# FFN output projection: the second residual gate moved into the weights for one column half, and a split final row tile

A Trainium2 kernel in Tile, reviewed for correctness before it was run.

## The reference

~~~python
import jax, jax.numpy as jnp
from jax import lax
import numpy as np
D_MODEL = 1024
BATCH = 1
SEQ = 512
DEPTH = 1
CHUNK = 64
SUB_CHUNK = 16
HG_DK = 128
HG_HEADS = D_MODEL // HG_DK
HG_DV = D_MODEL // HG_HEADS
HG_FD = HG_HEADS * HG_DK
HG_DI = HG_HEADS * HG_DV
LB_TAIL_LOGIT = 2.0
GM_BLOCK = 128
GM_WIDTH = D_MODEL
GM_GROUPS = 8
GM_CG = GM_WIDTH // GM_GROUPS
D_FF = -(-8 * D_MODEL // (3 * 256)) * 256
IN_WIDTH = 2 * HG_FD + 2 * HG_DI + 2 * GM_WIDTH + 2 * D_MODEL
IN_SPLITS = (HG_FD, 2 * HG_FD, 2 * HG_FD + HG_DI, 2 * HG_FD + 2 * HG_DI,
             2 * HG_FD + 2 * HG_DI + GM_WIDTH, 2 * HG_FD + 2 * HG_DI + 2 * GM_WIDTH,
             2 * HG_FD + 2 * HG_DI + 2 * GM_WIDTH + D_MODEL)
DEEPNORM_ALPHA = (2.0 * DEPTH) ** 0.25
DEEPNORM_BETA = (8.0 * DEPTH) ** -0.25
LN_EPS = 1e-5
RMS_EPS = 1e-6
kernel_name = "hybrid_hgrn2_gmlp_deepnorm_adaln_block"
def _layer_norm(x):
    x = x.astype(jnp.float32)
    xc = x - jnp.mean(x, axis=-1, keepdims=True)
    return xc * lax.rsqrt(jnp.mean(xc * xc, axis=-1, keepdims=True) + LN_EPS)
def _to_chunks(t, heads):
    b, s, _ = t.shape
    return t.reshape(b, s // CHUNK, CHUNK, heads, -1).transpose(0, 3, 1, 2, 4)
def hgrn2_mixer(zq, zf, zi, zg, lower_bound, norm_w):
    b_, s_, _ = zq.shape
    n_sub = CHUNK // SUB_CHUNK
    f = lower_bound + (1.0 - lower_bound) * jax.nn.sigmoid(zf.astype(jnp.float32))
    q = _to_chunks(jax.nn.silu(zq.astype(jnp.float32)), HG_HEADS)
    k = _to_chunks(1.0 - f, HG_HEADS)
    log_f = _to_chunks(jnp.log(f), HG_HEADS)
    v = _to_chunks(zi.astype(jnp.float32), HG_HEADS)
    cum = jnp.cumsum(log_f, axis=3)
    cum_last = cum[:, :, :, -1:, :]
    u_chunk = jnp.einsum('bhnlk,bhnlv->bhnkv', k * jnp.exp(cum_last - cum), v)
    decay = jnp.exp(cum_last[:, :, :, 0, :])
    def step(state, inp):
        dec, upd = inp
        return dec[..., None] * state + upd, state
    state0 = jnp.zeros((b_, HG_HEADS, HG_DK, HG_DV), jnp.float32)
    _, s_prev = lax.scan(step, state0, (jnp.moveaxis(decay, 2, 0), jnp.moveaxis(u_chunk, 2, 0)))
    s_prev = jnp.moveaxis(s_prev, 0, 2)
    o_inter = jnp.einsum('bhnlk,bhnkv->bhnlv', q * jnp.exp(cum), s_prev)
    shp = q.shape[:3] + (n_sub, SUB_CHUNK, HG_DK)
    ref = (cum - log_f)[:, :, :, ::SUB_CHUNK, :]
    q_sub = q.reshape(shp) * jnp.exp(cum.reshape(shp) - ref[:, :, :, :, None, :])
    key_pos = jnp.arange(CHUNK)
    sub_idx = jnp.arange(n_sub)
    key_ok = key_pos[None, :] < (sub_idx[:, None] + 1) * SUB_CHUNK
    expo = ref[:, :, :, :, None, :] - cum[:, :, :, None, :, :]
    k_sub = k[:, :, :, None] * jnp.exp(jnp.where(key_ok[:, :, None], expo, -jnp.inf))
    scores = jnp.einsum('bhnimk,bhnisk->bhnims', q_sub, k_sub)
    q_pos = sub_idx[:, None] * SUB_CHUNK + jnp.arange(SUB_CHUNK)[None, :]
    causal = key_pos[None, None, :] <= q_pos[:, :, None]
    scores = jnp.where(causal, scores, 0.0)
    o_intra = jnp.einsum('bhnims,bhnsv->bhnimv', scores, v).reshape(o_inter.shape)
    o = (o_inter + o_intra).transpose(0, 2, 3, 1, 4).reshape(b_, s_, HG_HEADS, HG_DV)
    o = o * lax.rsqrt(jnp.mean(o * o, axis=-1, keepdims=True) + RMS_EPS) * norm_w
    gate = jax.nn.silu(zg.astype(jnp.float32)).reshape(b_, s_, HG_HEADS, HG_DV)
    return (o * gate).reshape(b_, s_, HG_DI)
def gmlp_mixer(zu, zv, ln_w, ln_b, w_s, b_s):
    b_, s_, _ = zu.shape
    u = jax.nn.gelu(zu.astype(jnp.float32), approximate=False)
    v = jax.nn.gelu(zv.astype(jnp.float32), approximate=False)
    v = _layer_norm(v) * ln_w + ln_b
    v = v.reshape(b_, s_ // GM_BLOCK, GM_BLOCK, GM_GROUPS, GM_CG)
    pos = jnp.arange(GM_BLOCK) // CHUNK
    mask = pos[:, None] >= pos[None, :]
    w = jnp.where(mask[None], w_s, 0.0)
    sv = jnp.einsum('gts,bnsgc->bntgc', w, v) + b_s.T[None, None, :, :, None]
    return u * sv.reshape(b_, s_, GM_WIDTH)
def setup_inputs(seed: int = 0) -> dict:
    key = jax.random.key(seed)
    ks = jax.random.split(key, 24)
    def nrm(k, shape, scale):
        return jax.random.normal(k, shape, jnp.float32) * scale
    L = DEPTH
    return {
        "x": nrm(ks[0], (BATCH, SEQ, D_MODEL), 1.0),
        "c": nrm(ks[1], (BATCH, D_MODEL), 1.0),
        "w_ada": nrm(ks[2], (L, D_MODEL, 6 * D_MODEL), D_MODEL ** -0.5),
        "b_ada": nrm(ks[3], (L, 6 * D_MODEL), 0.01),
        "w_in": nrm(ks[4], (L, D_MODEL, IN_WIDTH), D_MODEL ** -0.5),
        "b_gate": nrm(ks[5], (L, 2, D_MODEL), 0.01),
        "hgrn_lb_logits": nrm(ks[6], (L + 1, HG_FD), 0.1).at[L].add(LB_TAIL_LOGIT),
        "hgrn_norm_w": 1.0 + nrm(ks[7], (L, HG_DV), 0.02),
        "w_proj_a": nrm(ks[8], (L, HG_DI, D_MODEL), HG_DI ** -0.5),
        "gmlp_ln_w": 1.0 + nrm(ks[9], (L, GM_WIDTH), 0.02),
        "gmlp_ln_b": nrm(ks[10], (L, GM_WIDTH), 0.02),
        "gmlp_ws": nrm(ks[11], (L, GM_GROUPS, GM_BLOCK, GM_BLOCK), GM_BLOCK ** -0.5),
        "gmlp_bs": 1.0 + nrm(ks[12], (L, GM_GROUPS, GM_BLOCK), 0.1),
        "w_proj_b": nrm(ks[13], (L, GM_WIDTH, D_MODEL), GM_WIDTH ** -0.5),
        "w_out": nrm(ks[14], (L, D_MODEL, D_MODEL), DEEPNORM_BETA * D_MODEL ** -0.5),
        "ln1_w": 1.0 + nrm(ks[15], (L, D_MODEL), 0.02),
        "ln1_b": nrm(ks[16], (L, D_MODEL), 0.02),
        "w_ffn_in": nrm(ks[17], (L, D_MODEL, 2 * D_FF), D_MODEL ** -0.5),
        "w_ffn_out": nrm(ks[18], (L, D_FF, D_MODEL), DEEPNORM_BETA * D_FF ** -0.5),
        "ln2_w": 1.0 + nrm(ks[19], (L, D_MODEL), 0.02),
        "ln2_b": nrm(ks[20], (L, D_MODEL), 0.02),
    }
def reference(x, c, w_ada, b_ada, w_in, b_gate, hgrn_lb_logits, hgrn_norm_w, w_proj_a,
              gmlp_ln_w, gmlp_ln_b, gmlp_ws, gmlp_bs, w_proj_b, w_out, ln1_w, ln1_b,
              w_ffn_in, w_ffn_out, ln2_w, ln2_b):
    lower_bounds = jnp.cumsum(jax.nn.softmax(hgrn_lb_logits.astype(jnp.float32), axis=0), axis=0)
    h = x.astype(jnp.float32)
    cond = jax.nn.silu(c.astype(jnp.float32))
    for l in range(DEPTH):
        mod = cond @ w_ada[l] + b_ada[l]
        sh1, sc1, g1, sh2, sc2, g2 = [m[:, None, :] for m in jnp.split(mod, 6, axis=-1)]
        u = _layer_norm(h) * (1.0 + sc1) + sh1
        z = u @ w_in[l]
        zq, zf, zi, zg, zu, zv, zga, zgb = jnp.split(z, IN_SPLITS, axis=-1)
        y_a = hgrn2_mixer(zq, zf, zi, zg, lower_bounds[l], hgrn_norm_w[l]) @ w_proj_a[l]
        y_b = gmlp_mixer(zu, zv, gmlp_ln_w[l], gmlp_ln_b[l], gmlp_ws[l], gmlp_bs[l]) @ w_proj_b[l]
        gate_a = jax.nn.sigmoid(zga + b_gate[l, 0])
        gate_b = jax.nn.sigmoid(zgb + b_gate[l, 1])
        mix = (gate_a * y_a + gate_b * y_b) @ w_out[l]
        h = _layer_norm(DEEPNORM_ALPHA * h + g1 * mix) * ln1_w[l] + ln1_b[l]
        u2 = _layer_norm(h) * (1.0 + sc2) + sh2
        a, bb = jnp.split(u2 @ w_ffn_in[l], 2, axis=-1)
        ffn = (jax.nn.silu(a) * bb) @ w_ffn_out[l]
        h = _layer_norm(DEEPNORM_ALPHA * h + g2 * ffn) * ln2_w[l] + ln2_b[l]
    return h.astype(x.dtype)
_first_inputs = setup_inputs
def setup_inputs(seed=0):
    import zlib
    import numpy as np
    out = dict(_first_inputs(seed))
    spreads = {}
    factors = {'b_ada': 6.447,
     'b_gate': 8.0,
     'hgrn_norm_w': 8.0,
     'gmlp_ln_w': 8.0,
     'gmlp_ln_b': 8.0,
     'gmlp_bs': 3.77,
     'ln1_w': 2.794,
     'ln1_b': 2.771,
     'ln2_w': 2.826,
     'ln2_b': 2.949}
    for name, (base, spread) in spreads.items():
        noise = np.random.default_rng([zlib.crc32(name.encode()), seed]).standard_normal(out[name].shape)
        drawn = base * np.exp(spread * noise) if base else spread * noise
        out[name] = __import__('jax').numpy.asarray(drawn.astype(out[name].dtype))
    for name, factor in factors.items():
        out[name] = (out[name] * factor).astype(out[name].dtype)
    return out
_narrow_inputs = setup_inputs
def setup_inputs(seed=0):
    out = dict(_narrow_inputs(seed))
    wider = {'hgrn_norm_w': 5.21,
     'gmlp_ln_w': 5.87,
     'gmlp_ln_b': 5.86,
     'ln1_w': 3.2,
     'ln1_b': 3.23,
     'ln2_w': 3.1,
     'ln2_b': 3.18}
    for name, times in wider.items():
        mean = out[name].mean()
        out[name] = (mean + times * (out[name] - mean)).astype(out[name].dtype)
    return out
_drawn_inputs = setup_inputs
def setup_inputs(seed=0):
    import zlib
    import numpy as np
    out = dict(_drawn_inputs(seed))
    spreads = {}
    factors = {}
    for name, (base, spread) in spreads.items():
        noise = np.random.default_rng([zlib.crc32(name.encode()), seed]).standard_normal(out[name].shape)
        drawn = base * np.exp(spread * noise) if base else spread * noise
        out[name] = __import__('jax').numpy.asarray(drawn.astype(out[name].dtype))
    for name, factor in factors.items():
        out[name] = (out[name] * factor).astype(out[name].dtype)
    return out
~~~

## The kernel before

This version passed the check below.

Parts that the change does not touch are left out, as marked.

~~~python
from contextlib import ExitStack
import concourse.bass as bass
import concourse.tile as tile
from concourse import mybir
from concourse.masks import make_identity
F32 = mybir.dt.float32
F32R = mybir.dt.float32r
U8 = mybir.dt.uint8
AF = mybir.ActivationFunctionType
OP = mybir.AluOpType
AX = mybir.AxisListType
PSUM = bass.MemoryType.PSUM
P = 128
T = 512
NT = T // P
D = 1024
KT = D // P
NH = 8
DFF = 2816
NF = DFF // P
ALPHA = 2.0 ** 0.25
LN_EPS = 1e-5
RMS_EPS = 1e-6
LNEXP = "natural_log_exp_and_others"
SUBS = [(0, 16), (16, 32), (48, 48), (96, 64)]
SK = 160
def f32(ap):
    return ap.bitcast(F32)
class Big:
# ... lines 30 to 32 left out
    def add(self, pool, n, dtype, name, tag):
        for _ in range(n // 4):
            self.u.append(pool.tile([P, 4, 512], dtype, name=f"{name}{len(self.u)}", tag=tag))
    def __getitem__(self, j):
        return self.u[j // 4][:, j % 4, :]
def body(ctx, tc, x, c, w_ada, b_ada, w_in, b_gate, lb_logits, norm_w, w_proj_a, g_ln_w, g_ln_b,
         g_ws, g_bs, w_proj_b, w_out, ln1_w, ln1_b, w_ffn_in, w_ffn_out, ln2_w, ln2_b, out):
    nc = tc.nc
    x, out = x[0], out[0]
    w_ada, b_ada, w_in, b_gate, norm_w = w_ada[0], b_ada[0], w_in[0], b_gate[0], norm_w[0]
    w_proj_a, g_ln_w, g_ln_b, g_ws, g_bs = w_proj_a[0], g_ln_w[0], g_ln_b[0], g_ws[0], g_bs[0]
    w_proj_b, w_out, ln1_w, ln1_b = w_proj_b[0], w_out[0], ln1_w[0], ln1_b[0]
    w_ffn_in, w_ffn_out, ln2_w, ln2_b = w_ffn_in[0], w_ffn_out[0], ln2_w[0], ln2_b[0]
    V, A, G, PE = nc.vector, nc.scalar, nc.gpsimd, nc.tensor
    cst = ctx.enter_context(tc.tile_pool(name="cst", bufs=1))
    st4 = ctx.enter_context(tc.tile_pool(name="st4", bufs=1))
    sm = ctx.enter_context(tc.tile_pool(name="sm", bufs=4))
    wp = ctx.enter_context(tc.tile_pool(name="wp", bufs=2))
    ua = ctx.enter_context(tc.tile_pool(name="ua", bufs=12))
    es_t = ExitStack()
    tmp = {"s2": es_t.enter_context(tc.tile_pool(name="st2", bufs=3)), "s4": es_t.enter_context(tc.tile_pool(name="sr", bufs=1)),
           "ada": ("adaacc", "adalo")}
    acc = ctx.enter_context(tc.tile_pool(name="acc", bufs=4, space=PSUM))
    side = ctx.enter_context(tc.tile_pool(name="side", bufs=4, space=PSUM))
    ctx.enter_context(tc.manual_schedule(engines={mybir.EngineType.PE, mybir.EngineType.SP}))
    def acc_ps():
        return acc.tile([P, 512], F32, name="acc")
    def side_ps():
        return side.tile([P, 512], F32, name="sps")
    def s2(name="s2"):
        return tmp["s2"].tile([P, 512], F32, name=name, tag="s2")
    def s4(shape, name):
        return tmp["s4"].tile(shape, F32, name=name, tag="s4")
    def ada_tile(name, dtype, i):
        if tmp["ada"] is None:
            return tmp["s2"].tile([P, 512], dtype, name=name, tag="s2")
        return tmp["s4"].tile([P, 512], dtype, name=name, tag=tmp["ada"][i], bufs=2 - i)
# ... lines 70 to 74 left out
    def later(n, fn):
        queued[0] += 1
        pending.append((clock[0] + n, queued[0], fn))
    def tick():
        clock[0] += 1
        run_due()
    def run_due(everything=False):
        while True:
            due = [e for e in pending if everything or e[0] <= clock[0]]
            if not due:
                return
            e = min(due, key=lambda e: e[:2])
            pending.remove(e)
            e[2]()
    class Block:
        def __init__(self, srcs, nk=8, ncol=256, pool=None, gate=None):
            self.srcs, self.nk, self.ncol, self.pool, self.gate = srcs, nk, ncol, pool, gate
            self.raw = self.hl = None
        def view(self, t):
            return t[:, 0:self.nk * self.ncol].rearrange("p (k c) -> p k c", k=self.nk)
        def load(self, nk=None):
            if self.raw is not None:
                return
            self.raw = self.view(wp.tile([P, 2048], F32, name="raw", tag="raw"))
            o = 0
            for s in self.srcs:
                n = s.shape[1]
                for k in range(0, self.nk, nk or self.nk):
                    m = nk or self.nk
                    nc.sync.dma_start(self.raw[:, k:k + m, o:o + n], s[k * P:(k + m) * P, :].rearrange("(k p) c -> p k c", p=P))
                o += n
        def split_part(self, k, n, eng=V):
            if self.hl is None:
                self.load()
                if self.pool is None:
                    self.hl = [self.view(wp.tile([P, 2048], F32R, name=m, tag=m)) for m in ("whi", "wlo")]
                else:
                    self.hl = [self.view(p.tile([P, 2048], F32R, name="wu", tag="u")) for p in self.pool()]
            hi, lo = self.hl
            if self.gate is not None:
                V.tensor_tensor(self.raw[:, k:k + n, :], self.raw[:, k:k + n, :],
                                self.gate()[:, None, :].to_broadcast([P, n, self.ncol]), OP.mult)
            A.activation(hi[:, k:k + n, :], self.raw[:, k:k + n, :], AF.Copy)
            eng.tensor_tensor(lo[:, k:k + n, :], self.raw[:, k:k + n, :], f32(hi[:, k:k + n, :]), OP.subtract)
# ... lines 119 to 123 left out
    class Factor:
# ... lines 125 to 127 left out
        LOADS = {1: "11", 5: "12", 2: "21", 6: "22"}
        SUMS = {5: ("11", "12"), 6: ("11", "22"), 7: ("12", "22"), 4: ("21", "11")}
        WHERE = {1: "11", 5: "11", 2: "21", 6: "11", 7: "12", 4: "21", 3: "22"}
        def load(self):
            q = self.LOADS.get(self.n)
            if q is None or q in self.w["raw"]:
                return
            t = (wp.tile([P, 2048], F32, name="raw", tag="raw") if q[1] == "1" else
                 ua.tile([P, 2048], F32, name="rawq", tag="u")).rearrange("p (k c) -> p k c", k=4)
            self.w["raw"][q] = t
            k, c = (int(i) - 1 for i in q)
            nc.sync.dma_start(t, self.w["src"][k * 512:(k + 1) * 512, c * 512:(c + 1) * 512].rearrange("(k p) c -> p k c", p=P))
        def split(self):
            if self.hl is not None:
                return
            self.load()
            raw = self.w["raw"]
            self.hl = [wp.tile([P, 2048], F32R, name=m, tag=m).rearrange("p (k c) -> p k c", k=4) for m in ("whi", "wlo")]
            src = raw[self.WHERE[self.n]]
            for k in (0, 2):
                ks = slice(k, k + 2)
                if self.n in self.SUMS:
                    a, b = self.SUMS[self.n]
                    V.tensor_tensor(raw[a][:, ks], raw[a][:, ks], raw[b][:, ks], OP.add)
                split_act(src[:, ks], self.hl[0][:, ks], self.hl[1][:, ks])
    FACTORS = (1, 2, 5, 6, 7, 4, 3)
    def factors(wd):
        w = {"src": wd, "raw": {}}
        return [Factor(w, n) for n in FACTORS]
    blocks = []
    bpos = [0]
    def get(lag=1):
        n = bpos[0]
        bpos[0] += 1
        blocks[n].split()
        def ahead():
            if n + 1 < len(blocks):
                blocks[n + 1].split()
            if n + 2 < len(blocks):
                blocks[n + 2].load()
        later(lag, ahead) if lag else ahead()
        return blocks[n].hl
    def mm3(ps, ah, al, bh, bl, start, stop):
        PE.matmul(ps, ah, bh, start=start, stop=False)
        PE.matmul(ps, ah, bl, start=False, stop=False)
        PE.matmul(ps, al, bh, start=False, stop=stop)
    def gemm_w(ps, w, cl, ah, al, t0=0, t1=T):
        for k in range(KT):
            mm3(ps[:, t0:t1], w[0][:, k, cl], w[1][:, k, cl], ah[k][:, t0:t1], al[k][:, t0:t1], k == 0, k == KT - 1)
            if k % 4 == 3:
                tick()
    def gemm_t(ps, w, tt, ah, al, k0=0, k1=KT):
        s = slice(tt * P, tt * P + P)
        for k in range(k0, k1):
            mm3(ps, ah[k][:, s], al[k][:, s], w[k // 4][0][:, k % 4, :], w[k // 4][1][:, k % 4, :], k == 0, k == KT - 1)
            if k % 4 == 3:
                tick()
    SEC = {n: i * D for i, n in enumerate(["q", "f", "i", "g", "u", "v", "ga", "gb"])}
    NL = 6
    def wcols(wd, c0, n):
        return wd[:, c0:c0 + n]
    for k in range(0, KT, 2):
        blocks.append(Block([w_in[k * P:(k + 2) * P, SEC["u"]:SEC["u"] + NL * P]], 2, NL * P))
    blocks.append(Block([wcols(w_in, SEC["u"] + NL * P, 256)]))
    blocks += factors(wcols(w_in, SEC["v"], D))
    blocks += [Block([wcols(w_in, SEC["gb"] + q * 256, 256)]) for q in range(4)]
    blocks += [Block([wcols(w_proj_b, q * 256, 256)]) for q in range(4)]
    blocks += factors(wcols(w_in, SEC["i"], D))
    fqg = [wcols(w_in, SEC[s] + h * P, P) for h in range(NH) for s in "fqg"]
    blocks += [Block(fqg[2 * i:2 * i + 2]) for i in range(12)]
    blocks += [Block([wcols(w_in, SEC["ga"] + q * 256, 256)]) for q in range(4)]
    blocks += [Block([wcols(w_proj_a, q * 256, 256)]) for q in range(4)]
    blocks += [Block([w_out[q % 2 * 512:(q % 2 + 1) * 512, q // 2 * 512:(q // 2 + 1) * 512]], 4, 512,
                     gate=lambda q=q: gate1[:, q // 2 * 512:(q // 2 + 1) * 512],
                     pool=(None if q == 1 else (lambda: (ub, ua)) if q == 3 else (lambda: (ub, ub)))) for q in range(4)]
    KB = [(0, 4), (4, 4), (8, 4), (20, 2), (12, 4), (16, 4)]
    ident = cst.tile([P, P], F32, name="ident")
    make_identity(nc, ident)
    one = s2("one")[:, 0:P]
    V.memset(one, 1.0)
    ones_r = cst.tile([P, P], F32R, name="ones")
    V.tensor_copy(ones_r, one)
    ones = f32(ones_r)
    mhalf = cst.tile([P, 4], F32, name="mhalf")
    V.memset(mhalf, -0.5)
    cond = cst.tile([P, 8], F32, name="cond")
    nc.scalar.dma_start(cond, c[0].rearrange("(a p) -> p a", p=P))
    A.activation(cond, cond, AF.Silu)
    par = cst.tile([P, P], F32, name="par")
    bmod = cst.tile([P, 8, 2], F32, name="bmod")
    bmod2 = cst.tile([P, 8, 2], F32, name="bmod2")
    mod1 = cst.tile([P, 8, 2], F32, name="mod1")
    mod2 = cst.tile([P, 8, 2], F32, name="mod2")
    hbg = cst.tile([P, 17], F32, name="hbg")
    hnw = hbg[:, 16:17]
    prow = s2("prow")[:, 0:P]
    V.memset(prow, 0.0)
    R_ADA, R_BG, R_LB, R_NW = 0, 48, 64, 80
# ... lines 226 to 229 left out
    xt = [ua.tile([P, 2, D], F32, name=f"x{i}", tag="u") for i in range(2)]
# ... lines 231 to 236 left out
    def ln_stats(xa):
        st = sm.tile([P, 2, 6], F32, name="bst")
        for i in range(2):
            V.bn_stats(st[:, i, :], xa[:, i * 512:(i + 1) * 512])
        return ln_fin(st)[1]
    def ln_fin(st):
        mv = sm.tile([P, 2], F32, name="mv")
        V.bn_aggr(mv, st)
        rn = sm.tile([P, 2], F32, name="rn")
# ... lines 246 to 254 left out
    def ada_load(src):
        ua = ada_pool[0]
        n = src.shape[1]
        raw = []
        for h in range(2):
            r = ua.tile([P, 4, 512], F32, name="ada", tag="u")
            for i in range(n):
                nc.sync.dma_start(r[:, :, i * 512 // n:(i + 1) * 512 // n],
                                  src[512 * h:512 * h + 512, i, :].rearrange("(k p) c -> p k c", p=P))
            raw.append(r)
        return raw
    def ada_acc(src, run=True):
        raw = ada_load(src)
        a = ada_tile("adaacc", F32, 0)
        def step(k, act=None):
# ... lines 270 to 272 left out
            elif k:
                V.scalar_tensor_tensor(a, r, cond[:, k:k + 1], a, op0=OP.mult, op1=OP.add)
            else:
                V.tensor_scalar(a, r, cond[:, k:k + 1], None, op0=OP.mult)
        if not run:
# ... lines 278 to 280 left out
        return a, None
    def ada_cols(k, m, b, s0, run=True):
        src = w_ada[:, s0 * D:(s0 + 2) * D].rearrange("r (s c) -> r s c", s=2)[:, :, k * P:(k + 2) * P]
        a, step = ada_acc(src, run)
        def fin(parts=None, b=b, js=(0, 1)):
            ps = side_ps().rearrange("p (o c) -> p o c", c=P)
            parts = parts or [a]
            for o, (j, i) in enumerate((j, i) for j in js for i in range(2)):
                for n, s in enumerate(parts):
                    PE.matmul(ps[:, o, :], s[:, i * 256 + j * P:i * 256 + (j + 1) * P], ones, start=n == 0, stop=n == len(parts) - 1)
            ks = slice(k + js[0], k + js[-1] + 1)
            V.tensor_tensor(m[:, ks, :], ps[:, 0:2 * len(js), 0].rearrange("p (k s) -> p k s", s=2), b[:, ks, :], OP.add)
        return fin if run else (fin, step)
    def ada_row(s0, q, g):
        a, _ = ada_acc(w_ada[:, s0 * D + q * 512:s0 * D + (q + 1) * 512].rearrange("r (s c) -> r s c", s=1))
# ... lines 296 to 298 left out
        def fin():
            ps = side_ps()
            PE.matmul(ps, ones_r, hi, start=True, stop=False)
            PE.matmul(ps, ones_r, lo, start=False, stop=True)
            V.tensor_tensor(g[:, q * 512:(q + 1) * 512], g[:, q * 512:(q + 1) * 512], ps, OP.add)
        return fin
# ... lines 305 to 311 left out
    ub = es_b.enter_context(tc.tile_pool(name="ub", bufs=5))
    gu = Big(ub, 8, F32, "gu", "u")
    lacc = [acc_ps() if j < 4 else side_ps() for j in range(NL)]
    tps = {}
    def warm(n):
        for _ in range(n):
            PE.matmul(lacc[NL - 1][:, 0:P], ones, ones, start=True, stop=True)
    def x_transpose(k, idle=()):
        tps[k] = side_ps()
        for tt in range(NT):
            if idle:
                warm(idle[tt])
            PE.transpose(tps[k][:, tt * P:(tt + 1) * P], xtile(tt)[:, k * P:(k + 1) * P], ident)
    def modulate(k):
        uf = s2("uf")
        A.activation(uf, tps[k], AF.Identity, bias=mod1[:, k, 0:1], scale=mod1[:, k, 1:2])
        A.activation(uh[k], uf, AF.Copy)
        V.tensor_tensor(ul[k], uf, f32(uh[k]), OP.subtract)
    def lead(k, w, half):
        js = [(lacc[j], slice(j * P, (j + 1) * P)) for j in range(half * NL // 2, (half + 1) * NL // 2)]
        wh, wl = w[0][:, k % 2, :], w[1][:, k % 2, :]
        for ps, cl in js:
            PE.matmul(ps, wh[:, cl], uh[k], start=k == 0, stop=False)
            PE.matmul(ps, wl[:, cl], uh[k], start=False, stop=False)
        for ps, cl in js:
            PE.matmul(ps, wh[:, cl], ul[k], start=False, stop=k == KT - 1)
    with tc.manual_schedule(engines={mybir.EngineType.DVE, mybir.EngineType.Activation, mybir.EngineType.Pool}):
        sts, mvs, rns = {}, {}, {}
        def x_stats(tt):
            sts[tt] = sm.tile([P, 2, 6], F32, name="bst")
            mvs[tt] = sm.tile([P, 2], F32, name="mv")
            rns[tt] = sm.tile([P, 2], F32, name="rn")
            for i in range(2):
                V.bn_stats(sts[tt][:, i, :], xtile(tt)[:, i * 512:(i + 1) * 512])
            V.bn_aggr(mvs[tt], sts[tt])
            V.tensor_scalar(rns[tt][:, 0:1], mvs[tt][:, 1:2], LN_EPS, None, op0=OP.add)
# ... lines 348 to 352 left out
        load_x((2, 3))
        ada = [ada_cols(0, mod1, bmod, 0, False)]
        blocks[0].load(1)
        for i in range(1, 3):
            ada.append(ada_cols(2 * i, mod1, bmod, 0, False))
            if i < 2:
                blocks[i].load()
        pps = side_ps()
        PE.transpose(pps[:, 0:P], prow, ident)
        for tt in range(NT):
            x_stats(tt)
            x_norm(tt)
# ... lines 365 to 370 left out
        G.tensor_scalar(hbg[:, 16:17], par[:, R_NW:R_NW + 1], 0.5, None, op0=OP.mult)
        def steps(p, k0, k1):
            for k in range(k0, k1):
                ada[p][1](k)
        fin, step = ada[0]
        prod = [s2("prod") for _ in range(2)]
        for k in range(8):
            step(k, prod[k - 6] if k >= 6 else None)
        blocks[0].split_part(0, 1)
        blocks[0].split_part(1, 1, G)
        x_transpose(0, (8, 6, 2, 2))
        fin(prod, js=(0,))
# ... lines 383 to 390 left out
        for p in range(KT // 2):
            k, w, nxt = 2 * p, blocks[p].hl, blocks[p + 1]
            more = k + 2 < KT
            blocks[p + 2].load()
            if p == 0:
                ada.append(ada_cols(6, mod1, bmod, 0, False))
            lead(k, w, 0)
            if more:
# ... lines 399 to 406 left out
            if more:
                nxt.split_part(0, 1)
            else:
                nxt.split()
            lead(k + 1, w, 0)
# ... lines 412 to 423 left out
    gate1 = st4.tile([P, D], F32, name="gate1", tag="gate")
    ada_jobs = [lambda q=q: ada_row(2, q, gate1) for q in range(2)]
    ada_jobs += [lambda k=k: ada_cols(k, mod2, bmod2, 3) for k in range(0, 8, 2)]
    def ada_next():
        if ada_jobs:
            later(7, ada_jobs.pop(0)())
    def zw(n, evac, ah=None, al=None, j0=0):
        for j in range(j0, j0 + n, 2):
            w = get()
            for i in range(2):
                ps = acc_ps()
                gemm_w(ps, w, slice(i * P, (i + 1) * P), ah or uh, al or ul)
                evac(j + i, ps)
    mix = {}
    def quarter(ap, i, j):
        return ap.u[j][:, :, i * 256:(i + 1) * 256]
    def mixes(pool, pinned=False):
        uq = {}
        def whole(i):
            t = pool.tile([P, 8, 256], F32, name="uq", tag="u")
            for j in range(2):
                uq[i, j] = t[:, 4 * j:4 * j + 4]
                ins = V.tensor_tensor(uq[i, j], f32(quarter(uh, i, j)), f32(quarter(ul, i, j)), OP.add)
                if pinned and i == 1:
                    tc.keep_in_program_order(ins)
        def part(n, src):
            t = pool.tile([P, 2, 4, 256], F32R, name="mix", tag="u")
# ... lines 451 to 468 left out
    def zt7(dst, fn=None):
# ... lines 470 to 474 left out
        for n in FACTORS:
            w = get()
            home = {1: "z", 2: "z", 5: "y", 3: "y"}.get(n, "x")
            if n in (1, 5, 6):
                ps[home] = [side_ps() if home == "y" else acc_ps() for _ in range(2)]
            for t in range(2):
                o = ps[home][t]
# ... lines 482 to 507 left out
    wst = ub.tile([P, 8, P], F32, name="wst", tag="u")
    nc.sync.dma_start(wst, g_ws.rearrange("g t s -> t g s"))
    gp = {}
    def gmlp_params():
        gp["lnp"] = ua.tile([P, 2, D], F32, name="glnp", tag="u")
        bcast_rows(gp["lnp"][:, 0, :], g_ln_w, D)
        bcast_rows(gp["lnp"][:, 1, :], g_ln_b, D)
        bw = ua.tile([P, 2, D], F32, name="bw", tag="u")
# ... lines 516 to 533 left out
    gv = [ub.tile([P, 2, D], F32, name=f"gv{i}", tag="u") for i in range(2)]
    zt7(lambda tt: gv[tt // 2][:, tt % 2, :], AF.Gelu)
    for tt in (2, 3, 0, 1):
        va = gv[tt // 2][:, tt % 2, :]
        bst = sm.tile([P, 2, 6], F32, name="bst")
# ... lines 539 to 566 left out
    vi = [ua.tile([P, 2, D], F32, name=f"vi{i}", tag="u") for i in range(2)]
# ... lines 568 to 572 left out
    ub = es_b.enter_context(tc.tile_pool(name="ubh", bufs=1))
    ogh = Big(ua, 8, F32R, "ogh", "u")
    ogl = Big(ua, 8, F32R, "ogl", "u")
    lbc = cst.tile([P, 4, 8], F32, name="lbc")
    l01 = cst.tile([P, 5, 8], F32, name="l01")
# ... lines 578 to 588 left out
    seg = ub.tile([P, T], F32, name="seg")
    V.memset(seg, 1.0)
    V.memset(seg.rearrange("p (c t) -> p c t", t=64)[:, :, 0:1], 0.0)
    mask = ub.tile([P, SK], U8, name="mask")
    io = s2("io")[:, 0:64]
    pi = cst.tile([P, 8], F32, name="pi")
# ... lines 595 to 604 left out
    pc = ub.tile([P, NT, 64], F32, name="pc")
    pf = ub.tile([P, NT, P], F32, name="pf")
# ... lines 607 to 613 left out
    def ut(d, n, bufs=1, shape=(P, T)):
        d[n] = ub.tile(list(shape), F32, name=n, tag=n, bufs=bufs)
        return d[n]
    def forget(h, ps):
# ... lines 618 to 624 left out
        C = ut(d, "C")
        V.tensor_tensor_scan(C, seg, lf, 0.0, OP.mult, OP.add)
        Cc = chunks(C)
        ref = sm.tile([P, 32], F32, name="ref", tag="ref", bufs=2)
# ... lines 629 to 644 left out
        dec = sm.tile([P, 8], F32, name="dec", tag="dec", bufs=2)
        V.tensor_copy(dec, chunks(e2)[:, :, 63])
        d["dv"] = dv = dec.rearrange("p (t s) -> p t s", s=2)
        d["dd"] = dd = sm.tile([P, 4], F32, name="dd", tag="dd", bufs=2)
# ... lines 649 to 690 left out
    def score_transpose(h):
        d = hs[h]
        ptp = side_ps().rearrange("p (t s) -> p t s", t=4)
        for t in range(NT):
            PE.transpose(ptp[:, t, :], pf[:, t, :], ident)
        d["pt"] = ut(d, "pt").rearrange("p (t s) -> p t s", t=4)
        A.activation(d["pt"], ptp, AF.Copy)
    def vh(h, t):
        return vi[t // 2][:, t % 2, h * P:(h + 1) * P]
    def state(h):
        d = hs[h]
        ups = side_ps().rearrange("p (t s) -> p t s", t=4)
        S = ut(d, "S", 1, (P, 3, P))
        for t in range(3):
            PE.matmul(ups[:, t, :], d["kd"][:, t, :], vh(h, t), start=True, stop=True)
        V.tensor_copy(S[:, 0, :], ups[:, 0, :])
        for t in range(1, 3):
            V.scalar_tensor_tensor(S[:, t, :], S[:, t - 1, :], d["dd"][:, t:t + 1], ups[:, t, :], op0=OP.mult, op1=OP.add)
    def read(h):
        d = hs[h]
        ops = side_ps().rearrange("p (t s) -> p t s", t=4)
        for t in range(NT):
            PE.matmul(ops[:, t, :], d["pt"][:, t, :], vh(h, t), start=True, stop=t == 0)
            if t:
                PE.matmul(ops[:, t, :], d["q3"][:, t, 0:2, :].rearrange("p a b -> p (a b)"), d["S"][:, t - 1, :],
                          start=False, stop=True)
        sq = s2("sq")
        A.activation(sq, ops.rearrange("p t s -> p (t s)"), AF.Square)
        ss = sm.tile([P, 4], F32, name="ss", tag="ss", bufs=2)
# ... lines 720 to 724 left out
    def gated(h):
        d = hs[h]
        otp = side_ps()
        for t in range(NT):
            PE.transpose(otp[:, t * P:(t + 1) * P], d["on"][:, t, :], ident)
        V.scalar_tensor_tensor(d["g"], otp, hnw, d["g"], op0=OP.mult, op1=OP.mult)
        split_act(d["g"], ogh[h], ogl[h])
    LAGS = ((3, key_transpose), (4, scores), (4, state), (6, score_transpose), (8, read), (12, gated))
    w = None
    for i in range(3 * NH):
# ... lines 735 to 737 left out
        ps = acc_ps()
        gemm_w(ps, w, slice((i % 2) * P, (i % 2 + 1) * P), uh, ul)
        (forget, query, ogate)[i % 3](h, ps)
        if i % 3 == 1:
            for n, fn in LAGS:
                later(n - (2 if n > 9 and h == NH - 1 else 0), lambda h=h, fn=fn: fn(h))
    def ev_ga(j, ps):
        A.activation(ga[j], ps, AF.Tanh, bias=hbg[:, j:j + 1], scale=0.5)
    ga = Big(ua, 4, F32, "ga", "u")
    zw(4, ev_ga)
    run_due(True)
    es_b.close()
    es_t.close()
    es_b = ExitStack()
    tmp.update(s2=es_b.enter_context(tc.tile_pool(name="ft2", bufs=6)), s4=es_b.enter_context(tc.tile_pool(name="ft4", bufs=1)), ada=None)
    ub = es_b.enter_context(tc.tile_pool(name="ubf", bufs=5))
# ... lines 754 to 769 left out
    h1 = [ua.tile([P, 2, D], F32, name=f"h1{i}", tag="u") for i in range(2)]
    def h1t(tt):
        return h1[tt // 2][:, tt % 2, :]
    for tt in range(NT):
        nc.sync.dma_start(h1t(tt), x[tt * P:(tt + 1) * P, :])
    l1 = ua.tile([P, 2, D], F32, name="l1p", tag="u")
# ... lines 776 to 778 left out
    NG = NF // 2
    raws = {}
    def ffn_load(*names):
        for n in names:
            g = int(n[1:])
            raws[n] = (wp.tile([P, 2048], F32, name="raw", tag="raw") if n[0] == "a" else
                       ua.tile([P, 2048], F32, name="rawu", tag="u")).rearrange("p (k c) -> p k c", k=8)
            c0 = g * 256 + (DFF if n[0] == "b" else 0)
            nc.sync.dma_start(raws[n], wcols(w_ffn_in, c0, 256).rearrange("(k p) c -> p k c", p=P))
    ffn_load("a1", "a0")
    ufh = [ua.tile([P, 8, 256], F32, name=f"ufh{i}", tag="u") for i in range(2)]
    left = {}
    def left_tile(pool, n):
        left[n] = pool.tile([P, 2, 4, 256], F32R, name=f"left{n}", tag="u")
# ... lines 793 to 800 left out
    def modulate2_first(tt, un):
        h, ts = tt // 2, slice(tt % 2 * P, (tt % 2 + 1) * P)
        for hf in range(2):
            tp = side_ps().rearrange("p (k t) -> p k t", k=4)
            for k in range(4):
                kk = 4 * hf + k
                PE.transpose(tp[:, k, :], un[:, kk * P:(kk + 1) * P], ident)
            for k in range(4):
                kk = 4 * hf + k
                dst = ufh[h][:, kk, ts]
                A.activation(dst, tp[:, k, :], AF.Identity, bias=mod2[:, kk, 0:1], scale=mod2[:, kk, 1:2])
            if not h:
                if tt == 0:
                    left_tile(ua, 1 + hf)
                left_split(1 + hf, ufh[0][:, 4 * hf:4 * hf + 4, ts], ts)
    def modulate2_second(tt):
        ts = slice(tt % 2 * P, (tt % 2 + 1) * P)
        if tt > 1:
            a11, a12 = ufh[0][:, 0:4, ts], ufh[0][:, 4:8, ts]
# ... lines 820 to 824 left out
            with ahead_of_weights():
                left_split(8, a21, ts)
                left_split(4, a22, ts)
                if tt == 3:
                    sums(1, 1, V)
                    sums(1, 2, V)
            s1 = s2("s1").rearrange("p (k t) -> p k t", k=4)
            with tc.high_priority(offset=120):
                V.tensor_tensor(s1, a21, a22, OP.subtract)
# ... lines 834 to 846 left out
    def pre_modulate(tt):
        ht = h1t(tt)
        with ahead_of_weights():
            uns[tt] = s4([P, D], "un")
            for hf in range(2):
                sl = slice(hf * 512, (hf + 1) * 512)
                normalise(uns[tt][:, sl], ht[:, sl], rn2[tt])
    for tt in range(NT):
        ht = h1t(tt)
        bst = sm.tile([P, 2, 6], F32, name="bst")
        for hf in range(2):
            first = hf == 0 and tt < 2
            ps = head[tt] if first else acc_ps()
            if not first:
                gemm_t(ps, wo[2 * hf:2 * hf + 2], tt, mh, ml)
            with ahead_of_weights():
                sl = slice(hf * 512, (hf + 1) * 512)
                V.scalar_tensor_tensor(ht[:, sl], ht[:, sl], ALPHA, ps, op0=OP.mult, op1=OP.add)
                V.bn_stats(bst[:, hf, :], ht[:, sl])
        with ahead_of_weights():
            mv, rn = ln_fin(bst)
            affine(ht, mv, rn, l1)
            rn2[tt] = ln_stats(ht)
        later(mlag[tt] - nlag[tt], lambda tt=tt: pre_modulate(tt))
        later(mlag[tt], lambda tt=tt: modulate2(tt, uns[tt]))
    t2s = {}
    def sums(g, which, eng):
# ... lines 874 to 879 left out
        elif which == 3:
            ins = eng.tensor_tensor(rb[:, 0:4], rb[:, 0:4], rb[:, 4:8], OP.add)
        else:
            ins = eng.tensor_tensor(ra[:, 4:8], ra[:, 4:8], t2s[g], OP.add)
    prods = {}
    nprod = [0]
    WHERE = {1: ("a", 0), 2: ("a", 4), 3: ("b", 4), 4: ("a", 4), 5: ("a", 0), 7: ("b", 0), 9: ("b", 0)}
    def wsplit(g, n):
        s = t2s[g] if n == 6 else raws[WHERE[n][0] + str(g)][:, WHERE[n][1]:WHERE[n][1] + 4]
        if n in (9, 3) and g == 0:
            t = ua.tile([P, 2, 4, 256], F32R, name="prod0", tag="u")
        else:
            t = wp.tile([P, 2, 4, 256], F32R, name="prod", tag=("whi", "wlo")[nprod[0] % 2])
# ... lines 893 to 896 left out
    def product(g, w, a, name, first, last, side):
        if first:
            banks[g, name] = (side_ps() if side else acc_ps()).rearrange("p (a t) -> p a t", a=2)
        ps = banks[g, name]
        for i in range(2):
            cl = slice(i * P, (i + 1) * P)
            for k in range(4):
                for wi, ai in ((0, 0), (1, 0), (0, 1)):
                    st = (i, k, wi, ai)
                    PE.matmul(ps[:, i, :], w[:, wi, k, cl], a[:, ai, k, :], start=first and st == (0, 0, 0, 0),
                              stop=last and st == (1, 3, 0, 1), skip_group_check=True)
            tick()
    hid = []
# ... lines 910 to 914 left out
    def collect(g, n):
        d = part.setdefault(g, {})
        ps = {k: banks.get((g, k)) for k in "xyz"}
        if n == 1:
            d["p1"] = wide(s2("p1"))
            with ahead_of_weights():
                A.activation(d["p1"], ps["z"], AF.Copy)
        elif n == 6:
            d["v6"] = wide(s2("v6"))
            V.tensor_tensor(d["v6"], ps["x"], d["p1"], OP.add)
        elif n == 2:
            d["sa"] = wide(s2("sa1"))
            A.activation(d["sa"], ps["z"], AF.Silu)
        elif n == 7:
            d["v67"] = wide(s2("v67"))
            V.tensor_tensor(d["v67"], ps["x"], d["p1"], OP.add)
        if n in (5, 7):
# ... lines 932 to 934 left out
        if n == 4:
            V.tensor_tensor(d["p1"], ps["x"], d["p1"], OP.add)
            A.activation(d["p1"], d["p1"], AF.Silu)
            if g % 2 == 0:
                hid.append(ua.tile([P, 4, 512], F32, name=f"hid{g // 2}", tag="u"))
# ... lines 940 to 943 left out
    PLAIN = {("a", 0, 0): (1, 1), ("a", 0, 1): (2, 2), ("b", 0, 0): (9, 1), ("b", 0, 1): (3, 2),
             ("a", 1, 0): (1, 8), ("a", 1, 1): (2, 4), ("b", 1, 0): (9, 8), ("b", 1, 1): (3, 4)}
    def plain(c, h, kh):
        n, m = PLAIN[c, h, kh]
        product(0, prods[0, n], left[m], c + str(h), kh == 0, kh == 1, c == "b")
        if c == "b" and kh == 1:
            sa = wide(s2("sa0"))
            A.activation(sa, banks[0, f"a{h}"], AF.Silu)
            if not hid:
                hid.append(ua.tile([P, 4, 512], F32, name="hid0", tag="u"))
            V.tensor_tensor(half(0, h), banks[0, f"b{h}"], sa, OP.mult)
    order = [(1, 1), ("a", 0, 0), ("a", 0, 1), ("b", 0, 0), ("b", 0, 1), (1, 2),
             ("a", 1, 0), ("a", 1, 1), ("b", 1, 0), ("b", 1, 1), (1, 6), (2, 1), (1, 7), (1, 5), (1, 4), (1, 3)]
    for g in range(2, NG):
        order += [(g, n) for n in ((6, 2, 7, 5, 1, 4, 3) if g + 1 < NG else (6, 2, 7, 5, 4, 3))]
        if g + 1 < NG:
            order[-3] = (g + 1, 1)
    ffn_load("b0", "b1", "a2", "b2")
    loaded = 2
    eng = {g: V if g < 3 else G for g in range(NG)}
    made = [0]
    def prepare(upto):
        while made[0] < min(upto, len(order)):
            e = order[made[0]]
            made[0] += 1
            if len(e) == 3:
                if e[1] == 0:
                    wsplit(0, PLAIN[e][0])
                continue
            g, n = e
            if n in (7, 4):
                sums(g, 3 if n == 7 else 4, eng[g])
            wsplit(g, n)
            if n == 1 and g > 1:
                sums(g, 1, eng[g])
                sums(g, 2, eng[g])
    HOME = {1: "z", 2: "z", 6: "x", 7: "x", 4: "x", 5: "y", 3: "y"}
    for i, e in enumerate(order):
        prepare(i + 4)
        if len(e) == 3:
            plain(*e)
            continue
        g, n = e
        if n == 6 and g >= 2 and loaded + 1 < NG:
            loaded += 1
            ffn_load(f"a{loaded}", f"b{loaded}")
        product(g, prods.pop((g, n)), left[n], HOME[n], n in (1, 6, 5), n in (2, 4, 3), HOME[n] == "y")
        collect(g, n)
    run_due(True)
    for hf in range(2):
        for k0, n in KB:
            blocks.append(Block([w_ffn_out[k0 * P:(k0 + n) * P, hf * 512:(hf + 1) * 512]], n, 512))
    blocks[bpos[0]].load()
    blocks[bpos[0] + 1].load()
    gate2 = st4.tile([P, D], F32, name="gate2", tag="gate")
    bcast_rows(gate2, b_ada[5 * D:6 * D], D)
    hsp = {}
    def hid_split(j):
        n = min(4, NF - 4 * j)
        hsp[j] = [p.tile([P, 4, 512], F32R, name="hs", tag="u") for p in ((ub, ub) if j < 2 else (ua, ub) if j == 2 else (ua, ua))]
        for i in range(0, n, 2):
            split_act(hid[j][:, i:i + 2], hsp[j][0][:, i:i + 2], hsp[j][1][:, i:i + 2])
    stf = [sm.tile([P, 2, 6], F32, name=f"stf{tt}", bufs=1) for tt in range(NT)]
    def ffn_mm(ps, w, k0, n, tt, cl=slice(0, 512)):
        s = slice(tt * P, (tt + 1) * P)
        for k in range(n):
            kk = k0 + k
            uh_, ul_ = hsp[kk // 4]
            mm3(ps[:, cl], uh_[:, kk % 4, s], ul_[:, kk % 4, s], w[0][:, k, cl], w[1][:, k, cl], kk == 0, kk == KB[-1][0] + KB[-1][1] - 1)
    def tail(hf, tt, ps):
        ht = h1t(tt)
        sl = slice(hf * 512, (hf + 1) * 512)
        t1 = s2("t1")
        V.tensor_tensor(t1, ps, gate2[:, sl], OP.mult)
        V.scalar_tensor_tensor(ht[:, sl], ht[:, sl], ALPHA, t1, op0=OP.mult, op1=OP.add)
        V.bn_stats(stf[tt][:, hf, :], ht[:, sl])
        if hf == 1:
            mv, rn = ln_fin(stf[tt])
            for i in range(2):
                s = slice(i * 512, (i + 1) * 512)
                affine(ht[:, s], mv, rn, l2[:, :, s])
                nc.sync.dma_start(out[tt * P:(tt + 1) * P, s], ht[:, s])
    hid_split(0)
    for hf in range(2):
        if hf:
            l2 = ua.tile([P, 2, D], F32, name="l2p", tag="u")
            bcast_rows(l2[:, 0, :], ln2_w, D)
            bcast_rows(l2[:, 1, :], ln2_b, D)
        ps = [acc_ps() for _ in range(NT)]
        nb = len(KB) - 2
        fin = None
        for i, (k0, n) in enumerate(KB[:nb]):
            w = get()
            if hf == 0:
                hid_split(KB[i + 1][0] // 4)
                if fin:
                    fin()
                fin = ada_row(5, i - 1, gate2) if i in (1, 2) else None
            for tt in range(NT):
                ffn_mm(ps[tt], w, k0, n, tt)
        ws = [get(), get()]
        if hf == 0:
            hid_split(KB[-1][0] // 4)
        for tt in range(NT):
            for (k0, n), w in zip(KB[nb:], ws):
                ffn_mm(ps[tt], w, k0, n, tt)
            tail(hf, tt, ps[tt])
    es_b.close()
_INS = ["x", "c", "w_ada", "b_ada", "w_in", "b_gate", "hgrn_lb_logits", "hgrn_norm_w", "w_proj_a",
        "gmlp_ln_w", "gmlp_ln_b", "gmlp_ws", "gmlp_bs", "w_proj_b", "w_out", "ln1_w", "ln1_b",
        "w_ffn_in", "w_ffn_out", "ln2_w", "ln2_b"]
_OUTS = [((1, 512, 1024), "float32")]
def kernel(**inputs):
    import numpy as _np
    import concourse.bacc as _bacc
    from concourse.bass_utils import run_bass_kernel_spmd as _run
    nc = _bacc.Bacc("TRN2", target_bir_lowering=False, num_devices=1)
    arrays, args = {}, []
    for name in _INS:
        a = _np.ascontiguousarray(inputs[name])
        arrays[f"in_{name}_dram"] = a
        args.append(nc.dram_tensor(f"in_{name}_dram", a.shape, mybir.dt.from_np(a.dtype), kind="ExternalInput").ap())
    for i, (shape, dtype) in enumerate(_OUTS):
        dt = mybir.dt.from_np(_np.dtype(dtype))
        args.append(nc.dram_tensor(f"out_{i}_dram", shape, dt, kind="ExternalOutput").ap())
    with tile.TileContext(nc) as tc, ExitStack() as ctx:
        body(ctx, tc, *args)
    r = _run(nc, [arrays], core_ids=[0])
    return r.results[0]["out_0_dram"]
~~~

## The change

For the right half of the output columns, `gate2` is multiplied into the `w_ffn_out` blocks before their hi/lo split. The tail then adds the PSUM result to `ALPHA * ht` in one vector instruction. The last row tile is handled in two 256-column parts: its final matmuls for the left part finish first, so their residual add and statistics can be taken before the right part is done. The statistics tile of that row tile grows to four groups, and `mm3` gains a pass-through for `skip_group_check` so the bank may be read between the two parts.

~~~diff
--- before.py
+++ after.py
@@ -166,12 +166,12 @@
             if n + 2 < len(blocks):
                 blocks[n + 2].load()
         later(lag, ahead) if lag else ahead()
         return blocks[n].hl
-    def mm3(ps, ah, al, bh, bl, start, stop):
-        PE.matmul(ps, ah, bh, start=start, stop=False)
-        PE.matmul(ps, ah, bl, start=False, stop=False)
-        PE.matmul(ps, al, bh, start=False, stop=stop)
+    def mm3(ps, ah, al, bh, bl, start, stop, skip=False):
+        PE.matmul(ps, ah, bh, start=start, stop=False, skip_group_check=skip)
+        PE.matmul(ps, ah, bl, start=False, stop=False, skip_group_check=skip)
+        PE.matmul(ps, al, bh, start=False, stop=stop, skip_group_check=skip)
     def gemm_w(ps, w, cl, ah, al, t0=0, t1=T):
         for k in range(KT):
             mm3(ps[:, t0:t1], w[0][:, k, cl], w[1][:, k, cl], ah[k][:, t0:t1], al[k][:, t0:t1], k == 0, k == KT - 1)
             if k % 4 == 3:
@@ -991,9 +991,10 @@
         collect(g, n)
     run_due(True)
     for hf in range(2):
         for k0, n in KB:
-            blocks.append(Block([w_ffn_out[k0 * P:(k0 + n) * P, hf * 512:(hf + 1) * 512]], n, 512))
+            blocks.append(Block([w_ffn_out[k0 * P:(k0 + n) * P, hf * 512:(hf + 1) * 512]], n, 512,
+                                gate=(lambda: gate2[:, 512:1024]) if hf else None))
     blocks[bpos[0]].load()
     blocks[bpos[0] + 1].load()
     gate2 = st4.tile([P, D], F32, name="gate2", tag="gate")
     bcast_rows(gate2, b_ada[5 * D:6 * D], D)
@@ -1002,22 +1003,29 @@
         n = min(4, NF - 4 * j)
         hsp[j] = [p.tile([P, 4, 512], F32R, name="hs", tag="u") for p in ((ub, ub) if j < 2 else (ua, ub) if j == 2 else (ua, ua))]
         for i in range(0, n, 2):
             split_act(hid[j][:, i:i + 2], hsp[j][0][:, i:i + 2], hsp[j][1][:, i:i + 2])
-    stf = [sm.tile([P, 2, 6], F32, name=f"stf{tt}", bufs=1) for tt in range(NT)]
-    def ffn_mm(ps, w, k0, n, tt, cl=slice(0, 512)):
+    stf = [sm.tile([P, 2 + 2 * (tt == NT - 1), 6], F32, name=f"stf{tt}", bufs=1) for tt in range(NT)]
+    def ffn_mm(ps, w, k0, n, tt, cl=slice(0, 512), end=True):
         s = slice(tt * P, (tt + 1) * P)
         for k in range(n):
             kk = k0 + k
             uh_, ul_ = hsp[kk // 4]
-            mm3(ps[:, cl], uh_[:, kk % 4, s], ul_[:, kk % 4, s], w[0][:, k, cl], w[1][:, k, cl], kk == 0, kk == KB[-1][0] + KB[-1][1] - 1)
-    def tail(hf, tt, ps):
+            mm3(ps[:, cl], uh_[:, kk % 4, s], ul_[:, kk % 4, s], w[0][:, k, cl], w[1][:, k, cl], kk == 0,
+                end and kk == KB[-1][0] + KB[-1][1] - 1, tt == NT - 1)
+    def tail(hf, tt, ps, parts):
         ht = h1t(tt)
-        sl = slice(hf * 512, (hf + 1) * 512)
-        t1 = s2("t1")
-        V.tensor_tensor(t1, ps, gate2[:, sl], OP.mult)
-        V.scalar_tensor_tensor(ht[:, sl], ht[:, sl], ALPHA, t1, op0=OP.mult, op1=OP.add)
-        V.bn_stats(stf[tt][:, hf, :], ht[:, sl])
+        n = 512 // stf[tt].shape[1] * 2
+        for i in parts:
+            cl = slice(i * n, (i + 1) * n)
+            sl = slice(hf * 512 + i * n, hf * 512 + (i + 1) * n)
+            if hf == 0:
+                t1 = s2("t1")
+                V.tensor_tensor(t1[:, cl], ps[:, cl], gate2[:, sl], OP.mult)
+            V.scalar_tensor_tensor(ht[:, sl], ht[:, sl], ALPHA, ps[:, cl] if hf else t1[:, cl], op0=OP.mult, op1=OP.add)
+            V.bn_stats(stf[tt][:, hf * 512 // n + i, :], ht[:, sl])
+        if (parts[-1] + 1) * n < 512:
+            return
         if hf == 1:
             mv, rn = ln_fin(stf[tt])
             for i in range(2):
                 s = slice(i * 512, (i + 1) * 512)
@@ -1044,11 +1052,14 @@
         ws = [get(), get()]
         if hf == 0:
             hid_split(KB[-1][0] // 4)
         for tt in range(NT):
-            for (k0, n), w in zip(KB[nb:], ws):
-                ffn_mm(ps[tt], w, k0, n, tt)
-            tail(hf, tt, ps[tt])
+            halves = ([0], [1]) if tt == NT - 1 and hf == 1 else ([0, 1],) if tt == NT - 1 else ([0],)
+            for i, parts in enumerate(halves):
+                m = 512 // len(halves)
+                for (k0, n), w in zip(KB[nb:], ws):
+                    ffn_mm(ps[tt], w, k0, n, tt, slice(i * m, (i + 1) * m), i + 1 == len(halves))
+                tail(hf, tt, ps[tt], parts)
     es_b.close()
 _INS = ["x", "c", "w_ada", "b_ada", "w_in", "b_gate", "hgrn_lb_logits", "hgrn_norm_w", "w_proj_a",
         "gmlp_ln_w", "gmlp_ln_b", "gmlp_ws", "gmlp_bs", "w_proj_b", "w_out", "ln1_w", "ln1_b",
         "w_ffn_in", "w_ffn_out", "ln2_w", "ln2_b"]
~~~

## The check

The check is the build for the chip, then a run in the instruction-level simulator with its race detector on. The run must end, and the outputs must be finite and agree with the reference within bounds. The ways it can end:

A. it passes
B. a data race: two accesses to the same memory (SBUF, PSUM or DRAM) that nothing orders, a PSUM bank conflict among them
C. a semaphore race: a wait that different increments can meet, or an increment or clear that is not ordered with a wait and can change what the wait sees
D. deadlock or hang: instructions wait on each other for ever, whether the build finds the cycle, the simulator stops, or the run times out
E. NaN or inf turns up in an output or on the way
F. wrong values: finite, but they differ from the reference by more than the check allows
G. a read of memory that was never written or still holds another tile's data, or an access out of bounds
H. the build refuses the kernel: no space, an operand or instruction that the hardware rules do not allow, or a check of the builder such as low-precision accumulation
I. the chip stops the program with an error

## The review, before the run

**Is `gate2` final before it scales weights?** Its writers are `bcast_rows(gate2, ...)` and the two `fin()` calls of `ada_row(5, i - 1, gate2)`. With `nb = 4`, `ada_row` runs at i = 1 and 2, and its `fin` at i = 2 and 3, all in hf = 0.
- The earliest split of an hf = 1 block is the look-ahead of the second call in `ws = [get(), get()]`, or the first `get()` of hf = 1. Both come after i = 3 in program order, so Tile sees a true read-after-write.
- The early `.load()` calls touch only `raw`; the lambda reads `gate2` at split time, when it is bound.

**Gate shape.** `gate2[:, 512:1024]` broadcast to `[P, n, 512]` matches `ncol=512`. The `w_out` blocks already use this form. The scaling happens once per block, before both `hi` and `lo` are made. hf = 0 blocks have no gate and still multiply `t1` by `gate2`, so no column is gated twice or missed.

**Tail indices.** For tt < 3, `shape[1]` is 2, so n = 512 and the statistics index is `hf`.
- For tt = 3, `shape[1]` is 4 and n = 512 // 4 * 2 = 256. hf = 0 writes groups 0 and 1; hf = 1 writes 2 and 3.
- `bn_aggr` runs only after part 1, because part 0 returns at 256 < 512. All four groups are then written, with equal counts.
- `t1[:, cl]` is written and read over the same columns. In hf = 1, `t1` is never evaluated.

**Accumulation for tt = 3, hf = 1.** `start` is true only at kk = 0, a full 512-column matmul that clears and sets the whole bank's bits.
- The half-width matmuls for kk = 12..19 all have `start=False`, so each column adds onto its own partial sum. Every column receives all 22 k-tiles: 14 at full width, 8 at half width.
- `stop` comes only with the second half, so DVE reads columns 0:256 while the group is open. All matmuls of this row tile carry `skip_group_check`.
- The passing kernel already does this: `collect(g, 6)` reads `ps["x"]` before product 4 closes it. The Trainium skill's PSUM page also allows a synchronised read in mid-group.

**PSUM bank conflict.** This place deserves the least trust. After part 0, DVE reads columns 0:256 while PE's next work is columns 256:512 of the same bank. The PSUM page says disjoint columns still collide.
- Tile orders any same-bank pair within a tensor. The right-half matmuls follow the read in program order, so they wait for the `scalar_tensor_tensor`. Some overlap is lost, but there is no race.
- `state` and `modulate2_first` already rely on this bank-level ordering, in the write-then-read direction.
- No cycle forms: the left-half read needs only left-half matmuls and `ht`.

**Slots.** `raw`, `whi` and `wlo` keep two buffers each. The gated splits wait on the gate chain, whose SP loads and PE matmuls come earlier in program order. One extra `t1` in the six-buffer `s2` tag is harmless. The four `acc` banks are recycled as before.

**Space.** `stf3` grows from 48 to 96 bytes per partition. The large visible pools in this phase come to about 204 KiB: 48 `wp`, 96 `ua`, 40 `ub`, 12 `ft2`, 4 `ft4`, 4 `st4`. That leaves about 4 KiB of the roughly 208 KiB usable. Visible `cst` and `sm` tiles total roughly 3.5 KiB, so a few dozen more bytes should fit, though some lines are hidden.

**Operands.** `scalar_tensor_tensor` has one PSUM input and one SBUF input, which is legal. 256-column F32R matmuls already occur in `product`.

**Numerics.** Scaling fp32 weights before the hi/lo split adds one rounding per weight. The result is the same sum to fp32 accuracy.

Chances: A 88%, B 3%, C 1%, D 2%, E 0.5%, F 2%, G 1%, H 2%, I 0.5%.

Forecast: A

## The result

The version passed the check. It also gave the right result on a Trainium2 chip.

## Which parts matter

Each of these was run through the same check:

- the change without its part at lines 995 to 995 (from `blocks.append(Block([w_ffn_out[k0 * P:(k0 + n) * P, hf * 512:(hf + 1) `) of the kernel before: gave wrong values ("output 0 (1, 512, 1024): relative error 1.462e-01 (under 2e-2 is asked for); farthest at (0, 280, 560): -2.8846957683563232 for 1.449611783027649")

## Why

The change moves one multiplication and splits one row tile. Four places carry the risk.

**The gate.** In `tail`, the product with `gate2` is now under `if hf == 0:`. For `hf == 1` the sum is `ALPHA * ht + ps`, so the gate must already be in the weights. It is put there by `gate=(lambda: gate2[:, 512:1024]) if hf else None`, through the `V.tensor_tensor(self.raw...` in `split_part`, before `hi` and `lo` are made.

The run without that part decides this point: wrong values, relative error 1.462e-01, farthest at row 280, column 560. Column 560 is in the right half. Row 280 is in row tile 2 (rows 256 to 383), which is not split, so the error comes from the missing gate and not from the two-part tail.

The gate is also complete when it is used. `ada_row(5, i - 1, gate2)` runs at i = 1 and 2, and its `fin` runs at i = 2 and 3 of the left half. The first right-half block is split no earlier than the last `get()` of the left half. Tile therefore sees the writes first and orders the read after them. Parentheses put `if hf` outside the lambda; inside it, left-half blocks would have a gate that is not None but returns None (not run).

**The open accumulation group.** For the last row tile, `start` is true only at kk = 0, in a 512-column matmul. `KB[:nb]` gives 4 + 4 + 4 + 2 = 14 k-tiles at full width; the last two blocks give 8 more, once per column half. Each column receives 22.

The loop over `halves` is outside the loop over blocks, so columns 0:256 are finished when `tail(..., [0])` reads them. With the loops exchanged and the tail left after the first block, a partial sum would be read (not run). The stop flag waits for the second half through `end and ...`. The earlier kernel already reads an open group: `collect(g, 6)` reads the x bank before product 4 sets stop.

**The shared bank.** DVE reads columns 0:256 while PE's next writes go to 256:512 of the same bank. Disjoint columns do not prevent a collision on this hardware. What prevents it is Tile, which orders any two accesses to one bank of a tensor; the right-half matmuls come later in code and wait. The race detector was on and found nothing.

**Statistics.** `512 // stf[tt].shape[1] * 2` is 512 for two groups and 256 for four. The index `hf * 512 // n + i` gives `hf` in the first case and 2·hf + i in the second. The early `return`, together with `if hf == 1:`, keeps `ln_fin` from running until all four groups are written. A last tile left at two groups would make n equal 512, so that already in the left half part 1 would address columns 512:1024 of the 512-column tiles `ps` and `t1` (not run).

**What is not settled.** Only the gate was run with a part left out. Whether the check needs `skip_group_check`, or the `end` argument, is not run. That the split saves time is not shown either.

## On a chip

A simulator pass alone leaves open how the chip treats DVE reading a bank that PE writes next: by the Trainium skill's page on PSUM, a collision there raises an error and can return wrong data, even on disjoint columns. Here the version also gave the right result on a Trainium2 chip; for other timings than those of that run, the kernel relies on the ordering that Tile generates.

## The review in hindsight

The forecast was right. Two steps decided it: following `gate2` from its last `fin` at i = 3 to the first gated split, and counting 14 full-width and 8 half-width k-tiles for each column of the last row tile. The review also saw that "no column is gated twice or missed", which is the property that the run without the gate breaks.

One precedent is less close than it could be. For the shared bank the review names, beside Tile's ordering, `state` and `modulate2_first`, and says itself that these show the write-then-read direction. The new case is a read followed by PE writes. A closer precedent stands in the same code: `collect(g, 6)` reads the x bank, and `product` for n = 7 then writes that bank. That one overlaps in bytes, so for disjoint columns the argument still rests on Tile's bank-level ordering, which the review did name.

## What to carry to other kernels

When a scale is moved from the result into an operand, check for each column range that it is applied exactly once, and that the scale is final at the first place where the operand is prepared; here, leaving it out of one half gave wrong values. When a PSUM tile is read in parts, count the contributions to each column before its read. Find what orders that read against the next matmul into the same bank, since disjoint columns alone do not keep two engines apart.
